# A change to a kernel

A Trainium2 kernel in raw Bass. Each change is traced through the code before it is run; then its result is given, and at the end why.

## The inputs

From the reference program:

~~~python
D_MODEL = 1024
BATCH = 1
SEQ = 512
DEPTH = 1
D_MIX = 2 * D_MODEL
D_POOL = D_MIX // 2
D_MLSTM = D_MIX - D_POOL
POOL_WINDOWS = (2, 4, 8, 16)
N_POOL_GROUPS = len(POOL_WINDOWS)
POOL_GROUP_DIM = D_POOL // N_POOL_GROUPS
N_HEADS = 4
HEAD_DIM = D_MLSTM // N_HEADS
QKV_BLOCK = 4
N_QKV_BLOCKS = D_MLSTM // QKV_BLOCK
CONV_WIDTH = 5
CHUNK = 128
N_DIRS = 2
EPS = 1e-6
NEG_INF = -1e30
DEPTH_2 = 2
N_MIXERS = 2
HEAD_DIM_2 = 64
ROPE_THETA = 10000.0
NORM_EPS = 1e-6
NSA_HEADS = 16
NSA_KV_HEADS = 4
CMP_LEN = 32
CMP_STRIDE = 16
CMP_HIDDEN = 256
SLC_LEN = 64
SLC_TOPK = 16
WIN_LEN = 512
FORCE_BONUS = 1e4
SLC_Q_CHUNK = 16
NSA_IN_DIM = NSA_HEADS * HEAD_DIM_2 + 6 * NSA_KV_HEADS * HEAD_DIM_2 + 3 * NSA_HEADS
SWA_HEADS = 16
SWA_KV_HEADS = 2
SWA_WINDOW = 128
SWA_IN_DIM = SWA_HEADS * HEAD_DIM_2 + 2 * SWA_KV_HEADS * HEAD_DIM_2
Q_BLOCK = 128
D_FF = 2816
CONV_WIDTH_2 = 3
N_A = (DEPTH_2 + 1) // 2
N_B = DEPTH_2 // 2
_drawn_inputs = setup_inputs
def setup_inputs(seed=0):
    out = dict(first_inputs(seed))
    for name, value in second_inputs(seed + 1).items():
        if name != "x":
            out[name + "_2"] = value
    return out
def setup_inputs(seed=0):
    import zlib
    import numpy as np
    out = dict(_drawn_inputs(seed))
    spreads = {}
    factors = {'conv_b': 3.187,
     'nsa_cmp_pe_2': 6.799,
     'nsa_gate_b_2': 3.787,
     'swa_b_qkv_2': 2.982,
     'swa_sinks_2': 59.28,
     'swa_b_o_2': 23.921,
     'ffn_conv_b_2': 3.977,
     'norm_mix_2': 6.056,
     'norm_ffn_2': 2.712,
     'norm_final_2': 7.768}
    for name, (base, spread) in spreads.items():
        noise = np.random.default_rng([zlib.crc32(name.encode()), seed]).standard_normal(out[name].shape)
        drawn = base * np.exp(spread * noise) if base else spread * noise
        out[name] = __import__('jax').numpy.asarray(drawn.astype(out[name].dtype))
    for name, factor in factors.items():
        out[name] = (out[name] * factor).astype(out[name].dtype)
    return out
~~~

## The kernel

This version passes the check below. Parts that the changes do not touch are left out, as marked.

~~~python
from contextlib import ExitStack
import numpy as np
import concourse.bass as bass
from concourse import mybir
F32 = mybir.dt.float32
F32R = mybir.dt.float32r
BF16 = mybir.dt.bfloat16
ALU = mybir.AluOpType
ACT = mybir.ActivationFunctionType
AX = mybir.AxisListType
P = 128
S = 512
NT = S // P
D = 1024
KT = D // P
# ... lines 16 to 23 left out
DH = 64
# ... lines 25 to 28 left out
FF = 2816
FT = FF // P
FTAPS = 3
RAW = 4
SPL = 2
# ... lines 34 to 36 left out
W0, T0, _w, _t = {}, {}, 0, 0
for _name, _n in STAGES:
    W0[_name], T0[_name] = _w, _t
# ... lines 40 to 59 left out
LAST_TILE = {"wo_pool": KT - 1, "wo_m": KT - 1, "nsa_o": KT - 1, "gu0": 2 * FT - 1, "swa_o": KT - 1, "gu1": 2 * FT - 1}
GATED = ["nsa", "gu0", "swa", "gu1"]
LOW_LAST = [("in", 31)] + [(stage, 1) for stage in GATED] + [("wo_m", 2), ("nsa_o", 2), ("swa", 2), ("swa_o", 2)]
LEFT = [4, 5, 6, 7, 2, 3, 0, 1]
def x_left(stage, k):
    return (KT - 1) * EDGES.index(stage) + k + 1
def last_in_bank(bank, stage, n):
    return max((T0[stage] + j for j in range(n) if BANK[T0[stage] + j] == bank), default=-1)
XST = [("in", 8), ("wo_pool", 8), ("wo_m", 8), ("nsa", 8), ("gu0", 8), ("down0", FT),
       ("swa", 8), ("gu1", 8), ("down1", FT)]
X0, _x = {}, 0
for _name, _n in XST:
    X0[_name] = _x
    _x += _n
COLS, _c = {}, 0
for _name, _n in [("g_in", 8), ("g_out", 8), ("pool_scale", 8), ("conv_w", 40), ("conv_b", 8), ("mh", 8),
                  ("skip", 8), ("b_gates", 1), ("g_mix0", 8), ("g_mix1", 8), ("g_ffn0", 8), ("g_ffn1", 8),
                  ("g_fin", 8), ("b_q", 8), ("b_k", 1), ("b_v", 1), ("b_o", 8), ("fcw0", 3 * FT), ("fcw1", 3 * FT),
                  ("fcb0", FT), ("fcb1", FT), ("pe_k", 32), ("pe_v", 32)]:
# ... lines 79 to 81 left out
NROW = 64
LOW_PARTS = [7, 8, 9, 10]
MERGED = {"nsa_o": 3 * KT, "swa_o": NT * KT + 3 * KT}
MERGED_PARTS = {"nsa_o": (6, 7), "swa_o": (0, 6)}
TURNED = [6, 7, 4, 5, 0, 1, 6, 7]
# ... lines 87 to 92 stand in the diff
def key_tiles(i, swa):
    return range(max(i - 1, 0), i + 1) if swa else range(i + 1)
OUT_DVE = 6
class Steps:
    def __init__(self, eng, sem):
# ... lines 98 to 102 left out
    def wait(self, n=None):
        self.eng.wait_ge(self.sem, self.off + (self.n if n is None else n))
def build(nc, a):
    with ExitStack() as ctx:
        def sb(name, shape, dt=F32):
            return ctx.enter_context(nc.sbuf_tensor("sb_" + name, shape, dt))
        def sem(name):
            return ctx.enter_context(nc.semaphore(name))
        R = sb("resid", [P, KT, S])
        XH = sb("x_hi", [P, KT, S], F32R)
        XL = sb("x_lo", [P, KT, S], F32R)
        raw = sb("raw", [P, RAW, KT, P])
        WH = sb("w_hi", [P, SPL, KT, P], F32R)
        WL = sb("w_lo", [P, SPL, KT, P], F32R)
# ... lines 117 to 119 left out
        ones = sb("ones", [P, P])
# ... lines 121 to 123 left out
        rstd = sb("rstd", [P, S])
        small = sb("small", [P, 160])
        PS = ctx.enter_context(nc.psum_tensor("ps", [P, 8, S], F32))
# ... lines 127 to 129 left out
        def rounded(scope, *parts):
            out, at = [], 0
            for name, start, shape in (*parts, ("end", NA, ())):
                if start > at:
                    scope.enter_context(nc.sbuf_tensor(f"sb_up_to_{parts[0][0]}_{name}", [P, start - at], F32))
# ... lines 135 to 147 left out
        def col(name, k=0):
            return cols[:, COLS[name] + k:COLS[name] + k + 1]
# ... lines 150 to 180 left out
        ACOL = carve(o_nm + S, 8, DH)
# ... lines 182 to 189 left out
        SQ, RMS = carve(0, 2, S), carve(1024, S)
# ... lines 191 to 216 left out
        SX = [carve(o1 + 8192 + 512 * i, HQ, CP) for i in range(2)]
        PTC = [carve(o1 + 10240 + 512 * i, 4, P) for i in range(2)]
        assert o2 + 4416 <= NA
        MID = carve(o, FT, S)
        AP_ = carve(o + 11264, 2, S + 2)
# ... lines 222 to 228 stand in the diff
            own, after = (H_R[:, :, HD * n:HD * (n + 1)] for n in (h, min(h + 1, HEADS - 1)))
            return part(C, h), own, after if h < HEADS - 1 else part(K1_R, 0)
        def map_parts(h):
            n = KEPT[h]
            return K1[:, 2 * h:2 * h + 2], K1_R[:, 2 * n:2 * n + 2], K1_R[:, 2 * h:2 * h + 2]
# ... lines 234 to 240 left out
        eps, warm = small[:, 120:121], small[:, 121:122]
        tok_std, tok_rstd = small[:, 0:4], small[:, 4:8]
# ... lines 243 to 256 left out
        tile_split = sem("tile_split")
        tile_used = sem("tile_used")
        freed = sem("freed")
        xh_ready, xl_ready = sem("xh_ready"), sem("xl_ready")
        x_free = sem("x_free")
        sq_ready, sq_acc, sq_sum, std_ready = sem("sq_ready"), sem("sq_acc"), sem("sq_sum"), sem("std_ready")
        gains_ready, ms_ready = sem("gains_ready"), sem("ms_ready")
        rstd_ready = sem("rstd_ready")
# ... lines 265 to 267 left out
        gained = sem("gained")
        out_d, out_p = sem("out_d"), sem("out_p")
        down_added = sem("down_added")
# ... lines 271 to 304 left out
        ff_conv, ff_silu, mid_ready, down_mm = sem("ff_conv"), sem("ff_silu"), sem("mid_ready"), sem("down_mm")
        out_done = sem("out_done")
        rstd_spread, rstd_copied, sq_pairs = sem("rstd_spread"), sem("rstd_copied"), sem("sq_pairs")
        block = ctx.enter_context(nc.Block())
        def psum(bank, n=S):
            return PS[:, bank, 0:n]
        def xst(name):
            return X0[name]
        @block.sync
        def _(sp):
            def constants():
                for dst, name in ((wqkv, "wqkv"), (bdm, "bdm"), (poolw, "pool_w"),
# ... lines 317 to 319 left out
                    sp.dma_start(dst, a[name]).then_inc(consts_in, 16)
            sp.dma_start(R[:, 0, :], a["x"][:, 0, :]).then_inc(x_in[0], 16)
            sp.dma_start(raw[:, 0], a["w"][stored(0)]).then_inc(raw_in[0], 16)
            for k in (2, 4, 6, 7):
                sp.dma_start(R[:, k, :], a["x"][:, k, :]).then_inc(x_in[k], 16)
            sp.dma_start(raw[:, 1], a["w"][stored(1)]).then_inc(raw_in[1], 16)
            sp.dma_start(cols[:, KT:], a["cols"][:, KT:]).then_inc(cols_in, 16)
            for w in range(2, RAW):
                sp.dma_start(raw[:, w], a["w"][stored(w)]).then_inc(raw_in[w], 16)
            sp.wait_ge(zero_set, 3)
            constants()
            for w in range(RAW, NW):
                if w == RAW:
                    sp.wait_ge(w0_lo, 2)
# ... lines 334 to 343 stand in the diff
            nc.gpsimd.memset(eps, EPS).then_inc(zero_set, 1)
            nc.gpsimd.memset(place_w, 0.0).then_inc(zero_set, 1)
            step = Steps(pool, o_step)
            def attention_out(stage, units, v0, swa):
                def weight(v):
# ... lines 349 to 355 left out
                    spread = lambda x: x.unsqueeze(3).broadcast_to([P, 2, pairs, DH])
                    inv = spread(tot[:, v % 2, :, 0:pairs])
# ... lines 358 to 362 left out
                    nc.gpsimd.tensor_tensor(out, inv, spread(g), ALU.mult).then_inc(w_ready, 1)
# ... lines 364 to 366 left out
                pool.wait_ge(tile_used, W0[stage])
                if not swa:
                    pool.wait_ge(cs_out, 2 * NT)
                for u in range(groups):
# ... lines 371 to 400 left out
                    if swa and u in LOW_PARTS:
# ... lines 402 to 407 left out
                        if part == len(LOW_PARTS) - 1:
                            ins.then_inc(tile_split, 1)
# ... lines 410 to 421 left out
            for w in range(1, NW):
# ... lines 423 to 437 left out
                for stage in GATED:
                    if w == W0[stage] + 1:
                        pool.wait_ge(xl_ready, X0[stage] + KT)
                if w == 1:
                    pool.wait_ge(xl_ready, KT)
                if w == W0["wo_m"] + 1:
                    pool.wait_ge(xl_ready, X0["wo_m"] + KT)
                if w == W0["nsa"] + 2:
                    pool.wait_ge(sq_acc, 7 * 3)
# ... lines 447 to 449 left out
                if w == GATES:
                    nc.gpsimd.tensor_tensor(WH[:, w % SPL, :, DH:DH + 3 * HQ], raw[:, w % RAW, :, 0:3 * HQ],
                                            WH[:, w % SPL, :, 0:3 * HQ].bitcast(F32), ALU.subtract).then_inc(tile_split, 1)
                    continue
                nc.gpsimd.tensor_tensor(WL[:, w % SPL], raw[:, w % RAW], WH[:, w % SPL].bitcast(F32), ALU.subtract
# ... lines 455 to 467 stand in the diff
            act.dma_start(cols[:, 0:KT], a["cols"][:, 0:KT]).then_inc(gain_in, 16)
            for k in (1, 3, 5):
                act.dma_start(R[:, k, :], a["x"][:, k, :]).then_inc(x_in[k], 16)
            act.wait_ge(zero_set, 3)
            nc.scalar.copy(warm, eps)
            def high(w):
# ... lines 474 to 476 left out
                if w >= SPL:
                    act.wait_ge(tile_used, w - SPL + 1)
                nc.scalar.copy(WH[:, w % SPL], raw[:, w % RAW]).then_inc(hi_made, 1)
            def square(q, k, ready=None):
                if ready:
                    act.wait_ge(*ready(k))
                if k == 0 and q:
                    act.wait_ge(rstd_ready, q)
                if k >= 3:
                    act.wait_ge(sq_acc, 7 * q + k - 2)
                nc.scalar.activation(SQ[:, k % 2] if k else RMS, R[:, k], ACT.Square).then_inc(sq_ready, 1)
            def times_gain(ready, gain, behind=None, order=range(KT)):
                for n, k in enumerate(order):
                    if behind and k < KT - 1:
                        act.wait_ge(x_free, x_left(behind, k))
                    act.wait_ge(*ready(n))
                    nc.scalar.mul(XH[:, k], R[:, k], col(gain, k)).then_inc(xh_ready, 1)
            def root(q, bank=7):
                nc.scalar.activation(warm, eps, ACT.Sqrt)
                act.wait_ge(sq_sum, q + 1)
                nc.scalar.activation(RMS, psum(bank), ACT.Sqrt, scale=1.0 / D, bias=eps).then_inc(std_ready, 1)
            act.wait_ge(gain_in, 16)
            for k in range(KT):
                act.wait_ge(x_in[k], 16)
                nc.scalar.mul(XH[:, k], R[:, k], col("g_in", k)).then_inc(xh_ready, 1)
                if k == 0:
                    act.wait_ge(raw_in[0], 16)
                    nc.scalar.copy(WH[:, 0, KT // 2:], raw[:, 0, KT // 2:]).then_inc(w0_rest, 1)
# ... lines 505 to 513 left out
            for j in range(1, 32):
                if j == 27:
                    act.wait_ge(pooled_ready, KT)
                    nc.scalar.copy(POOLW_R[:, 1], poolw).then_inc(poolw_hi, 1)
                if j == 31:
                    act.wait_ge(x_low_done, 1)
                    for k in range(KT):
                        nc.scalar.copy(XL[:, k], pooled[:, k]).then_inc(pooled_hi, 1)
                if 3 <= j < 31:
                    high(j + 2)
                if j in (11, 13):
                    n = (j - 11) // 2
                    act.wait_ge(qk_mm, n + 1)
                    nc.scalar.copy(QK[:, 4 * n:4 * n + 4].rearrange("p k a b -> p (k a b)"), psum(7)).then_inc(qk_out, 1)
# ... lines 528 to 538 left out
            act.wait_ge(tile_used, W0["wo_pool"])
            for k in range(KT):
                act.wait_ge(yp_ready, k + 1)
                nc.scalar.copy(XH[:, k], SZ[:, k]).then_inc(xh_ready, 1)
# ... lines 543 to 571 left out
            def decay(h, j):
                act.wait_ge(wd_ready, 2 * (h + 1))
                for d in range(2):
# ... lines 575 to 577 left out
                    bias = ACOL[:, j, 32 * d + h:32 * d + h + 1]
# ... lines 579 to 659 left out
            def compressed_tokens(tokens):
                for n in tokens:
                    for hh in range(2):
# ... lines 663 to 665 left out
                        nc.scalar.activation(out[:, hh, :, 0:CMP], tok[:, :, n % 16, n // 16:n // 16 + CMP], ACT.Identity,
                                             bias=cols[half, COLS["pe_v"] + n:COLS["pe_v"] + n + 1]).then_inc(xv_ready, 1)
# ... lines 668 to 728 left out
            def attention(units, v0, swa, last_query=None):
                def exps(v):
# ... lines 731 to 734 left out
                    for hh in range(2):
                        act.wait_ge(nmax, 2 * v + hh + 1)
                        for r in range(pairs):
                            ins = nc.scalar.activation(PE_[:, v % 2, hh, n * r:n * (r + 1)],
                                                       PS[:, 2 + 2 * (v % 2) + hh, n * r:n * (r + 1)], ACT.Exp, scale=-1.0,
                                                       bias=nmr[:, v % 4, hh, r:r + 1],
# ... lines 741 to 756 left out
                last = v0 + len(units)
# ... lines 758 to 781 left out
            def ffn(layer, q):
                w0, wd = W0[f"gu{layer}"], W0[f"down{layer}"]
# ... lines 784 to 787 left out
                def silu(f):
                    act.wait_ge(ff_conv, layer * FT + f + 1)
                    nc.scalar.activation(SA[:, f % 2], CV[:, f % 2], ACT.Silu).then_inc(ff_silu, 1)
                high(w0 + 3)
                def hidden_high(f):
                    act.wait_ge(mid_ready, layer * FT + f + 1)
                    nc.scalar.copy(XH[:, f % 4], MID[:, f]).then_inc(xh_ready, 1)
                for f in range(1, FT):
                    high(w0 + 2 * f + 2)
                    if f == FT - 1:
                        for n in range(4):
                            act.wait_ge(x_free, x_left(f"gu{layer}", n))
# ... lines 800 to 804 left out
                for f in range(FT):
                    if f < FT - 1:
                        high(wd + f + 2)
                    if f == 6 and layer == 0:
                        act.wait_ge(xl_ready, X0["down0"] + 4)
                        for dst, name in ((cs, "cos"), (sn, "sin")):
                            act.dma_start(dst, a[name]).then_inc(consts_in, 16)
                    if f + 4 < FT:
                        act.wait_ge(tile_used, wd + f + 1)
# ... lines 814 to 826 left out
            nc.scalar.activation(warm, eps, ACT.Sqrt)
            high(W0["swa"] + 4)
            act.wait_ge(sq_sum, 4 + 1)
            nc.scalar.activation(RMS, psum(7), ACT.Sqrt, scale=1.0 / D, bias=eps).then_inc(std_ready, 1)
            def add_bias(j):
                if j in (0, 9):
                    act.wait_ge(freed, T0["swa"] + j + 1)
                    b, bias = TB[:, j // 9], col("b_v") if j == 0 else b_last
                else:
                    act.wait_ge(q_scaled, j)
                    b, bias = psum(BANK[T0["swa"] + j]), col("b_k") if j == 1 else col("b_q", j - 2)
                nc.scalar.activation(b, b, ACT.Identity, bias=bias).then_inc(qb_ready, 1)
# ... lines 839 to 846 left out
            nc.scalar.copy(VS[:, :, 0:2, 0:DH], values).then_inc(tok_out, 1)
            act.wait_ge(sink_ready, 1)
            nc.scalar.activation(VW[:, :, 0:2, 0:DH], values, ACT.Copy, scale=but_first).then_inc(tok_out, 1)
# ... lines 850 to 854 left out
                if v == 0:
                    add_bias(9)
                else:
                    high(W0["swa"] + 11)
            attention(SWA_UNITS, len(NSA_UNITS), True, last_query)
# ... lines 860 to 882 stand in the diff
            def split_rest(x, gain, order=range(KT), at=0):
                for n, k in enumerate(order):
                    dve.wait_ge(xh_ready, X0[x] + at + n + 1)
                    nc.vector.scalar_tensor_tensor(XL[:, k], R[:, k], col(gain, k), XH[:, k].bitcast(F32),
                                                   ALU.mult, ALU.subtract).then_inc(xl_ready, 1)
            def add_square(q, k):
                dve.wait_ge(sq_ready, 8 * q + k + 1)
                if 7 * q + k > 1:
                    dve.wait_ge(sq_acc, 7 * q + k - 1)
                nc.vector.tensor_tensor(RMS, RMS, SQ[:, k % 2], ALU.add).then_inc(sq_acc, 1)
            def add_two_squares(k):
                for n, total in enumerate((RMS, rstd[:])):
                    dve.wait_ge(sq_ready, 8 + 2 * k + n + 1)
                    dve.wait_ge(sq_acc, 7 + max(2 * (k - 2) + n + 1, 0))
                    nc.vector.tensor_tensor(total, total, SQ[:, n], ALU.add).then_inc(sq_acc, 1)
            def inverse(q, out):
                dve.wait_ge(std_ready, q + 1)
                nc.vector.reciprocal(out, RMS).then_inc(rstd_ready, 1)
                dve.wait_ge(rstd_ready, q + 1)
            def product(stage, j):
                dve.wait_ge(tile_used, W0[stage] + j + 1)
                return BANK[T0[stage] + j]
            def lo(stage, k, src):
                dve.wait_ge(xh_ready, X0[stage] + k + 1)
                nc.vector.tensor_tensor(XL[:, k], src, XH[:, k].bitcast(F32), ALU.subtract).then_inc(xl_ready, 1)
            def add_residual(stage, bias=None, tiles=range(KT), behind=None):
                for k in tiles:
                    b = product(stage, k)
                    if bias:
                        ins = nc.vector.scalar_tensor_tensor(R[:, k], psum(b), col(bias, k), R[:, k], ALU.add, ALU.add)
                    else:
                        ins = nc.vector.tensor_tensor(R[:, k], psum(b), R[:, k], ALU.add)
# ... lines 915 to 917 left out
            def norm_tile(k, gain, by):
                nc.vector.scalar_tensor_tensor(R[:, k], R[:, k], col(gain, k), by, ALU.mult, ALU.mult).then_inc(normed, 1)
            dve.wait_ge(raw_in[0], 16)
            halves = (slice(0, KT // 2), slice(KT // 2, KT))
            nc.vector.tensor_copy(WH[:, 0, halves[0]], raw[:, 0, halves[0]]).then_inc(w0_hi, 1)
            dve.wait_ge(gain_in, 16)
            for ks, made in zip(halves, (w0_hi, w0_rest)):
                dve.wait_ge(made, 1)
                nc.vector.tensor_tensor(WL[:, 0, ks], raw[:, 0, ks], WH[:, 0, ks].bitcast(F32), ALU.subtract).then_inc(w0_lo, 1)
# ... lines 927 to 955 left out
            def conv_tile(p, j):
                b = product("in", p)
                nc.vector.tensor_tensor(U[:, j, UPAD:UPAD + S], psum(b), rstd[:], ALU.mult).then_inc(freed, 1)
# ... lines 959 to 1300 left out
            def attention(units, v0, swa, queries=None):
# ... lines 1302 to 1342 left out
                last = v0 + len(units)
# ... lines 1344 to 1367 left out
            def masks_and_sinks():
                step.mark(nc.vector.tensor_scalar(but_first, ident[:, 0:1], -1.0, 1.0, ALU.mult, ALU.add))
                step.mark(nc.vector.tensor_copy(banded[:, 1:P], masks[:, 2, 1:]))
                step.mark(nc.vector.tensor_copy(banded[:, P:2 * P], masks[:, 1]))
                step.mark(nc.vector.memset(banded[:, 0:1], 0.0))
                left, (rest0, rest1) = rows[:, 48:64], (sink_rest[:, 0], sink_rest[:, 1])
                step.mark(nc.vector.memset(oneb[:], 1.0))
                step.mark(nc.vector.tensor_tensor(sink_at, ident[:, 0:3], ident[:, DH:DH + 3], ALU.add))
                for n, rest in enumerate((rest0, rest1, None)):
                    step.mark(nc.vector.tensor_copy(sink_parts[:, n], left))
                    step.wait()
                    if rest is not None:
                        step.mark(nc.vector.tensor_tensor(rest, left, sink_parts[:, n], ALU.subtract))
                        step.wait()
                        left = rest
                step.mark(nc.vector.tensor_scalar(sink_rows[:], sink_parts[:, 0], sink_at[:, 0:1], None, ALU.mult))
                step.wait()
                step.mark(nc.vector.scalar_tensor_tensor(sink_rows[:], sink_parts[:, 1], sink_at[:, 1:2], sink_rows[:], ALU.mult, ALU.add))
                step.wait()
                nc.vector.scalar_tensor_tensor(sink_rows[:], sink_parts[:, 2], sink_at[:, 2:3], sink_rows[:], ALU.mult, ALU.add
                                               ).then_inc(sink_ready, 1)
            def ffn(layer):
                st, t0 = f"gu{layer}", T0[f"gu{layer}"]
                fcw = cols[:, COLS[f"fcw{layer}"]:COLS[f"fcw{layer}"] + 3 * FT]
                fcb = cols[:, COLS[f"fcb{layer}"]:COLS[f"fcb{layer}"] + FT]
                step.mark(nc.vector.memset(AP_[:, :, 0:2], 0.0))
                step.wait()
                def rest(f):
                    dve.wait_ge(xh_ready, X0[f"down{layer}"] + f + 1)
                    nc.vector.tensor_tensor(XL[:, f % 4], MID[:, f], XH[:, f % 4].bitcast(F32), ALU.subtract).then_inc(xl_ready, 1)
                def hidden(f):
                    b = f % 2
                    w = [fcw[:, t * FT + f:t * FT + f + 1] for t in range(3)]
                    bias = fcb[:, f:f + 1]
                    bank = product(st, 2 * f)
                    nc.vector.tensor_tensor(AP_[:, b, 2:2 + S], psum(bank), rstd[:], ALU.mult).then_inc(freed, 1)
                    dve.wait_ge(freed, t0 + 2 * f + 1)
                    step.mark(nc.vector.tensor_scalar(CV[:, b], AP_[:, b, 0:S], w[0], bias, ALU.mult, ALU.add))
                    step.wait()
                    step.mark(nc.vector.scalar_tensor_tensor(CV[:, b], AP_[:, b, 1:1 + S], w[1], CV[:, b], ALU.mult, ALU.add))
                    step.wait()
                    nc.vector.scalar_tensor_tensor(CV[:, b], AP_[:, b, 2:2 + S], w[2], CV[:, b], ALU.mult, ALU.add
                                                   ).then_inc(ff_conv, 1)
                    if f == FT - 1:
                        rest(0)
                    bank = product(st, 2 * f + 1)
                    nc.vector.tensor_tensor(TU[:, b], psum(bank), rstd[:], ALU.mult).then_inc(freed, 1)
                    dve.wait_ge(freed, t0 + 2 * f + 2)
                    dve.wait_ge(ff_silu, layer * FT + f + 1)
                    nc.vector.tensor_tensor(MID[:, f], TU[:, b], SA[:, b], ALU.mult).then_inc(mid_ready, 1)
                for f in range(FT):
                    hidden(f)
                for f in range(1, 4):
                    rest(f)
# ... lines 1422 to 1429 stand in the diff
                    else:
                        dve.wait_ge(tile_used, W0[f"down{layer}"] + FT)
                    nc.vector.tensor_tensor(R[:, k], psum(k), R[:, k], ALU.add).then_inc(down_added, 1)
            attention(NSA_UNITS, 0, False)
            dve.wait_ge(merged, NT * KT)
# ... lines 1435 to 1443 left out
            inverse(3, rstd[:])
            ffn(0)
            split_rest("swa", "g_mix1", LEFT)
            for k in range(1, KT):
                add_square(4, k)
            inverse(4, rstd[:])
            dve.wait_ge(consts_in, 16 * 20)
            t0 = T0["swa"]
            def scaled(j):
                b = product("swa", j)
                if j == 0:
                    dve.wait_ge(freed, t0)
                    nc.vector.tensor_tensor(TB[:, 0], psum(b), rstd[:], ALU.mult).then_inc(freed, 1)
                elif j == 9:
                    dve.wait_ge(freed, t0 + 9)
                    nc.vector.scalar_tensor_tensor(TB[:, 1], psum(b), float(DH) ** -0.5, rstd[:], ALU.mult, ALU.mult).then_inc(freed, 1)
                else:
                    nc.vector.tensor_tensor(psum(b), psum(b), rstd[:], ALU.mult).then_inc(q_scaled, 1)
# ... lines 1462 to 1473 left out
            step.mark(nc.vector.tensor_scalar(b_last, col("b_q", 7), float(DH) ** -0.5, None, ALU.mult))
# ... lines 1475 to 1481 left out
            add_residual("swa_o", "b_o", tiles=range(KT - 1), behind=lambda k: k and add_square(5, k))
            split_rest("gu1", "g_ffn1", range(5))
            add_residual("swa_o", "b_o", tiles=[KT - 1])
            split_rest("gu1", "g_ffn1", range(5, KT), 5)
            add_square(5, KT - 2)
# ... lines 1487 to 1502 stand in the diff
            def norm(q):
                pe.wait_ge(sq_acc, 7 * (q + 1))
                if q == 0:
                    pe.wait_ge(zero_set, 2)
                mm(psum(7), ones[:], RMS, start=True, stop=True).then_inc(sq_sum, 1)
            def two_norms():
                pe.wait_ge(sq_acc, 7 * 3)
                mm(psum(7), ones[:], RMS, start=True, stop=True).then_inc(sq_sum, 1)
                mm(psum(6), ones[:], rstd[:], start=True, stop=True).then_inc(sq_sum, 1)
# ... lines 1512 to 1514 left out
            def channel_major(stage, j, n):
                w, t = W0[stage] + j, T0[stage] + j
                wait_bank(t)
                pe.wait_ge(*((hi_made, w) if (stage, j) in LOW_LAST else (tile_split, w)))
                s = w % SPL
                order = LEFT if stage == "swa" else range(KT)
                if j == 0 and stage != "in" and stage not in MERGED:
                    for n_, k in enumerate(order):
                        pe.wait_ge(xh_ready, X0[stage] + n_ + 1)
                        mm(psum(BANK[t]), WH[:, s, k], XH[:, k], start=(n_ == 0), stop=False)
                        mm(psum(BANK[t]), WL[:, s, k], XH[:, k], start=False, stop=False)
                    for n_, k in enumerate(order):
                        pe.wait_ge(xl_ready, X0[stage] + n_ + 1)
                        ins = mm(psum(BANK[t]), WH[:, s, k], XL[:, k], start=False, stop=(n_ == KT - 1))
                    ins.then_inc(tile_used, 1)
                    return
                if w == GATES:
                    for x in (XH, XL):
                        for k in range(KT):
                            ins = mm(psum(BANK[t]), WH[:, s, k], x[:, k], start=(x is XH and k == 0), stop=(x is XL and k == KT - 1))
                    ins.then_inc(tile_used, 1)
                    return
                if (stage, j) in LOW_LAST:
                    for x in (XH, XL):
# ... lines 1539 to 1542 left out
                    pe.wait_ge(tile_split, w)
                    for k in range(KT):
                        ins = mm(psum(BANK[t]), WL[:, s, k], XH[:, k], start=False, stop=(k == KT - 1))
                    ins.then_inc(tile_used, 1)
                    return
                for k in range(KT):
                    if j == 0:
                        pe.wait_ge(xh_ready, X0[stage] + k + 1)
                        pe.wait_ge(xl_ready, X0[stage] + k + 1)
# ... lines 1552 to 1557 left out
                ins.then_inc(tile_used, 1)
            def first_tile():
                out = psum(BANK[0])
                def high(k):
                    pe.wait_ge(*((w0_hi, 1) if k < KT // 2 else (w0_rest, 1)))
                    pe.wait_ge(xh_ready, k + 1)
# ... lines 1564 to 1567 left out
                def rest(k):
                    pe.wait_ge(xl_ready, k + 1)
# ... lines 1570 to 1928 left out
            def attention(stage, units, v0, swa, lead=None, last_tile=None):
# ... lines 1930 to 1995 left out
                def output(v, turned):
# ... lines 1997 to 1999 left out
                    if not turned:
                        turn_weight(v, slice(0, P)).then_inc(w_half, 1)
# ... lines 2002 to 2012 left out
                last = v0 + len(units)
# ... lines 2014 to 2025 left out
                for v in range(v0, last):
                    if v + 2 == last and not swa:
                        pe.wait_ge(p_exp, 2 * (last - 1))
# ... lines 2029 to 2032 left out
                    if v + 1 < last:
                        turn(v + 1, None if first else v)
                    if v + 3 < last:
# ... lines 2036 to 2038 left out
                    if not first:
                        output(v, v + 1 < last)
# ... lines 2041 to 2043 left out
                merged_part(stage, 0, range(most, KT))
                merged_part(stage, 1, range(3, KT))
            def ffn(layer, q):
                st, sd = f"gu{layer}", f"down{layer}"
                w0, t0, x0 = W0[st], T0[st], X0[st]
# ... lines 2049 to 2055 stand in the diff
                    if f == 0:
                        for k in order:
                            if last_in_bank(k, st, 2 * FT) >= 0:
                                pe.wait_ge(freed, last_in_bank(k, st, 2 * FT) + 1)
                            mm(psum(k), WH[:, s, k], XH[:, x], start=True, stop=False)
                            mm(psum(k), WL[:, s, k], XH[:, x], start=False, stop=False)
                        pe.wait_ge(xl_ready, xd + 1)
                        for k in order:
                            ins = mm(psum(k), WH[:, s, k], XL[:, x], start=False, stop=False)
                        ins.then_inc(tile_used, 1)
                        continue
                    pe.wait_ge(xl_ready, xd + f + 1)
                    for n, k in enumerate(LEFT if f == FT - 1 else range(KT)):
                        mm(psum(k), WH[:, s, k], XH[:, x], start=False, stop=False)
                        mm(psum(k), WH[:, s, k], XL[:, x], start=False, stop=False)
                        ins = mm(psum(k), WL[:, s, k], XH[:, x], start=False, stop=(f == FT - 1))
                        if f == FT - 1 and n < KT - 1:
                            ins.then_inc(down_mm, 1)
                    ins.then_inc(tile_used, 1)
            pe.wait_ge(cs_arg, NT)
            attention("nsa_o", NSA_UNITS, 0, False, last_chunk)
            pe.wait_ge(o_done, len(NSA_UNITS))
            linear("nsa_o", first=2)
            ffn(0, 3)
            pe.wait_ge(down_added, 2)
            first_two("swa")
            pe.wait_ge(down_added, KT)
            linear("swa", 9, 4, first=2)
            attention("swa_o", SWA_UNITS, len(NSA_UNITS), True, None, lambda: channel_major("swa", 9, 10))
# ... lines 2085 to 2102 stand in the diff
def _vec(v):
    return v.reshape(-1, P).T
_QUADS = [np.arange(16 * q, 16 * q + 16) for q in range(2)]
PERM = np.concatenate([np.concatenate([x, x + 32]) for x in _QUADS])
def _constants():
# ... lines 2108 to 2205 left out
~~~

## The check

Each version is built for the chip and then run in the instruction-level simulator with its race detector on. The run must end, and the outputs must be finite and agree with the reference within bounds. A version can fail by a data race, a semaphore race, a deadlock, NaN or inf, wrong values, a read of memory that it has not written, or a refusal by the build. The simulator fills memory that was never written with NaN and refuses most reads of bytes that still belong to an earlier tile.

## Change 1, to the kernel above

~~~diff
--- before.py
+++ after.py
@@ -87,6 +87,7 @@
 NSA_UNITS = [(c, 1 if i >= 2 else 2, m, i) for i in range(NT) for c in range(0, 8, 1 if i >= 2 else 2) for m in range(2)]
 SWA_UNITS = [(c, 2, 0, i) for cs_, is_ in (((0, 2, 4), (1, 2, 0)), ((6,), (0, 1, 2)), ((0, 2, 4, 6), (3,))) for i in is_ for c in cs_]
 KEPT = {1: 0, 2: 1, 3: 1}
+SIDES = (slice(0, S // 2), slice(S // 2, S))
 HALVES = (slice(0, P // 2), slice(P // 2, P))
 def score_columns(i, swa):
     return P * len(key_tiles(i, swa)) + (1 if swa and i == 0 else 0)
@@ -222,7 +223,7 @@
         CV = carve(o + 12292, 2, S)
         SA = carve(o + 13316, 2, S)
         TU = carve(o + 14340, 2, S)
-        SQ6 = [CV[:, 0], CV[:, 1], SA[:, 0], SA[:, 1]]
+        SQ8 = [CV[:, 0], CV[:, 1], SA[:, 0], SA[:, 1], RMS, SQ[:, 1], SQ[:, 0], TU[:, 0]]
         TB = KW
         def score_parts(h):
             part = lambda x, n: x[:, 2 * n:2 * n + 2].rearrange("p e (a b) -> p (e a) b", b=HD)
@@ -334,10 +335,13 @@
                 else:
                     sp.wait_ge(tile_split, w - RAW)
                 sp.dma_start(raw[:, w % RAW], a["w"][stored(w)]).then_inc(raw_in[w % RAW], 16)
+            for k in range(KT):
+                sp.wait_ge(out_d, k + 1)
+                sp.dma_start(a["out"][:, k, SIDES[0]], R[:, k, SIDES[0]]).then_inc(out_done, 16)
             for k in range(OUT_DVE):
-                sp.wait_ge(out_d, k + 1)
-                sp.dma_start(a["out"][:, k, :], R[:, k, :]).then_inc(out_done, 16)
-            sp.wait_ge(out_done, 16 * KT)
+                sp.wait_ge(out_d, KT + k + 1)
+                sp.dma_start(a["out"][:, k, SIDES[1]], R[:, k, SIDES[1]]).then_inc(out_done, 16)
+            sp.wait_ge(out_done, 16 * 2 * KT)
         @block.gpsimd
         def _(pool):
             nc.gpsimd.memset(ones[:], 1.0).then_inc(zero_set, 1)
@@ -455,13 +459,19 @@
                                         ).then_inc(tile_split, 1)
                 if w == W0["wo_m"]:
                     gated(range(2, 6))
-            for n in (0, 2):
-                pool.wait_ge(sq_ready, 8 * 6 + n + 2)
-                nc.gpsimd.tensor_tensor(SQ6[n], SQ6[n], SQ6[n + 1], ALU.add).then_inc(sq_pairs, 1)
+            for n, m in ((0, 1), (2, 3), (4, 5), (6, 7), (0, 2), (4, 6)):
+                if m == n + 1:
+                    pool.wait_ge(sq_ready, 8 * 6 + m + 1)
+                else:
+                    pool.wait_ge(sq_pairs, m // 2 + 1)
+                nc.gpsimd.tensor_tensor(SQ8[n][:, SIDES[0]], SQ8[n][:, SIDES[0]], SQ8[m][:, SIDES[0]], ALU.add).then_inc(sq_pairs, 1)
+            for n in (0, 2, 4):
+                pool.wait_ge(sq_ready, 8 * 7 + n + 2)
+                nc.gpsimd.tensor_tensor(SQ8[n][:, SIDES[1]], SQ8[n][:, SIDES[1]], SQ8[n + 1][:, SIDES[1]], ALU.add).then_inc(sq_pairs, 1)
             pool.wait_ge(rstd_copied, 1)
             for n, k in enumerate(range(OUT_DVE, KT)):
                 pool.wait_ge(gained, n + 1)
-                nc.gpsimd.tensor_tensor(R[:, k], R[:, k], rstd[:], ALU.mult).then_inc(out_p, 1)
+                nc.gpsimd.tensor_tensor(R[:, k, SIDES[1]], R[:, k, SIDES[1]], rstd[:, SIDES[1]], ALU.mult).then_inc(out_p, 1)
         @block.scalar
         def _(act):
             step = Steps(act, act_step)
@@ -860,23 +870,26 @@
             residual_squares("swa_o", 5)
             times_gain(lambda k: (freed, T0["swa_o"] + k + 1), "g_ffn1", "swa_o")
             ffn(1, 5)
-            for n, k in enumerate(LEFT):
-                act.wait_ge(down_added, KT + n + 1)
-                if n == 7:
-                    act.wait_ge(sq_acc, 7 * 6 + 1)
-                nc.scalar.activation(SQ6[n] if n < 4 else RMS if n == 4 else SQ[:, n % 2], R[:, k], ACT.Square
-                                     ).then_inc(sq_ready, 1)
+            def last_root(side):
+                act.wait_ge(sq_sum, 7 + side)
+                nc.scalar.activation(tok_std[:, 2 * side:2 * side + 2], PS[:, 4 + 2 * side:6 + 2 * side, 0], ACT.Sqrt,
+                                     scale=1.0 / D, bias=eps).then_inc(std_ready, 1)
             nc.scalar.activation(warm, eps, ACT.Sqrt)
-            act.wait_ge(sq_sum, 7)
-            nc.scalar.activation(tok_std, PS[:, 4:8, 0], ACT.Sqrt, scale=1.0 / D, bias=eps).then_inc(std_ready, 1)
-            act.wait_ge(sq_ready, 8 * 7)
+            for side, cols_ in enumerate(SIDES):
+                for n, k in enumerate(LEFT):
+                    act.wait_ge(down_added, KT * (side + 1) + n + 1)
+                    nc.scalar.activation(SQ8[n][:, cols_], R[:, k, cols_], ACT.Square).then_inc(sq_ready, 1)
+                    if side and n == 3:
+                        last_root(0)
+            last_root(1)
+            act.wait_ge(sq_ready, 8 * 8)
             for k in range(OUT_DVE, KT):
-                nc.scalar.mul(R[:, k], R[:, k], col("g_fin", k)).then_inc(gained, 1)
-            act.wait_ge(rstd_spread, 2)
-            nc.scalar.copy(rstd[:], psum(3)).then_inc(rstd_copied, 1)
+                nc.scalar.mul(R[:, k, SIDES[1]], R[:, k, SIDES[1]], col("g_fin", k)).then_inc(gained, 1)
+            act.wait_ge(rstd_spread, 3)
+            nc.scalar.copy(rstd[:, SIDES[1]], PS[:, 3, SIDES[1]]).then_inc(rstd_copied, 1)
             for k in range(OUT_DVE, KT):
                 act.wait_ge(out_p, k - OUT_DVE + 1)
-                act.dma_start(a["out"][:, k, :], R[:, k, :]).then_inc(out_done, 16)
+                act.dma_start(a["out"][:, k, SIDES[1]], R[:, k, SIDES[1]]).then_inc(out_done, 16)
         @block.vector
         def _(dve):
             step = Steps(dve, dve_step)
@@ -1422,8 +1435,9 @@
                 for f in range(FT):
                     if f + 4 < FT:
                         rest(f + 4)
-                if layer == 0:
-                    masks_and_sinks()
+                if layer:
+                    return
+                masks_and_sinks()
                 for n, k in enumerate(LEFT):
                     if n < KT - 1:
                         dve.wait_ge(down_mm, (KT - 1) * layer + n + 1)
@@ -1487,16 +1501,27 @@
             add_square(5, KT - 1)
             inverse(5, rstd[:])
             ffn(1)
-            for k in range(5, KT):
-                dve.wait_ge(sq_ready, 8 * 6 + k + 1)
-                dve.wait_ge(sq_acc, 7 * 6 + k - 5)
-                nc.vector.tensor_tensor(RMS, RMS, SQ[:, k % 2], ALU.add).then_inc(sq_acc, 1)
-            dve.wait_ge(std_ready, 7)
-            nc.vector.reciprocal(tok_rstd, tok_std).then_inc(rstd_ready, 1)
+            def last_inverse(side):
+                dve.wait_ge(std_ready, 7 + side)
+                nc.vector.reciprocal(tok_rstd[:, 2 * side:2 * side + 2], tok_std[:, 2 * side:2 * side + 2]).then_inc(rstd_ready, 1)
+            for side, cols_ in enumerate(SIDES):
+                for n, k in enumerate(LEFT):
+                    dve.wait_ge(down_mm, KT - 1 + KT * side + n + 1)
+                    nc.vector.tensor_tensor(R[:, k, cols_], PS[:, k, cols_], R[:, k, cols_], ALU.add).then_inc(down_added, 1)
+                    if side and n == 3:
+                        last_inverse(0)
             dve.wait_ge(sq_ready, 8 * 7)
             dve.wait_ge(rstd_spread, 1)
+            for k in range(KT):
+                nc.vector.scalar_tensor_tensor(R[:, k, SIDES[0]], R[:, k, SIDES[0]], col("g_fin", k), PS[:, 2, SIDES[0]],
+                                               ALU.mult, ALU.mult).then_inc(out_d, 1)
+                if k == 5:
+                    last_inverse(1)
+            dve.wait_ge(sq_ready, 8 * 8)
+            dve.wait_ge(rstd_spread, 2)
             for k in range(OUT_DVE):
-                nc.vector.scalar_tensor_tensor(R[:, k], R[:, k], col("g_fin", k), psum(2), ALU.mult, ALU.mult).then_inc(out_d, 1)
+                nc.vector.scalar_tensor_tensor(R[:, k, SIDES[1]], R[:, k, SIDES[1]], col("g_fin", k), PS[:, 2, SIDES[1]],
+                                               ALU.mult, ALU.mult).then_inc(out_d, 1)
         @block.tensor
         def _(pe):
             mm = nc.tensor.matmul
@@ -2049,7 +2074,7 @@
                 wd, xd = W0[sd], X0[sd]
                 linear(st, 2 * FT, q)
                 order = sorted(range(KT), key=lambda k: last_in_bank(k, st, 2 * FT))
-                for f in range(FT):
+                for f in range(FT - 2 if layer else FT):
                     s, x = (wd + f) % SPL, f % 4
                     pe.wait_ge(tile_split, wd + f)
                     pe.wait_ge(xh_ready, xd + f + 1)
@@ -2085,18 +2110,43 @@
             pe.wait_ge(o_done, len(NSA_UNITS) + len(SWA_UNITS))
             linear("swa_o", first=2)
             ffn(1, 5)
-            pe.wait_ge(down_added, KT + 4)
-            for n, squares in enumerate((SQ6[0], SQ6[2], RMS)):
-                pe.wait_ge(*((sq_pairs, n + 1) if n < 2 else (sq_acc, 7 * 6 + 3)))
-                for i in range(NT):
-                    ins = mm(PS[:, 4 + i, 0:1], squares[:, P * i:P * (i + 1)], ones[:, 0:1], start=(n == 0), stop=(n == 2))
-            ins.then_inc(sq_sum, 1)
-            pe.wait_ge(rstd_ready, 7)
-            pe.wait_ge(down_added, 2 * KT)
-            for bank in (2, 3):
-                for i in range(NT):
+            def token_sums(side):
+                lists = [(SQ8[0], sq_pairs, 5), (SQ8[4], sq_pairs, 6)] if side == 0 else [
+                    (SQ8[0], sq_pairs, 7), (SQ8[2], sq_pairs, 8), (SQ8[4], sq_pairs, 9), (SQ8[6], sq_ready, 8 * 7 + 7),
+                    (SQ8[7], sq_ready, 8 * 8)]
+                for n, (squares, ready, value) in enumerate(lists):
+                    pe.wait_ge(ready, value)
+                    for i in range(2 * side, 2 * side + 2):
+                        ins = mm(PS[:, 4 + i, 0:1], squares[:, P * i:P * (i + 1)], ones[:, 0:1], start=(n == 0), stop=(n == len(lists) - 1))
+                ins.then_inc(sq_sum, 1)
+            def spread(side, bank):
+                pe.wait_ge(rstd_ready, 7 + side)
+                for i in range(2 * side, 2 * side + 2):
                     ins = nc.tensor.transpose(PS[:, bank, P * i:P * (i + 1)], tok_rstd[:, i:i + 1].broadcast_to([P, P]), ident[:])
                 ins.then_inc(rstd_spread, 1)
+            wd, xd = W0["down1"], X0["down1"]
+            for side, cols_ in enumerate(SIDES):
+                for f in (FT - 2, FT - 1):
+                    s, x = (wd + f) % SPL, f % 4
+                    pe.wait_ge(tile_split, wd + f)
+                    pe.wait_ge(xh_ready, xd + f + 1)
+                    pe.wait_ge(xl_ready, xd + f + 1)
+                    for n, k in enumerate(LEFT):
+                        out = PS[:, k, cols_]
+                        mm(out, WH[:, s, k], XH[:, x, cols_], start=False, stop=False)
+                        mm(out, WH[:, s, k], XL[:, x, cols_], start=False, stop=False)
+                        ins = mm(out, WL[:, s, k], XH[:, x, cols_], start=False, stop=(f == FT - 1))
+                        if f == FT - 1:
+                            ins.then_inc(down_mm, 1)
+                        if side and f == FT - 1 and n == 1:
+                            pe.wait_ge(down_added, 2 * KT)
+                            token_sums(0)
+                        if side and f == FT - 1 and n == 6:
+                            spread(0, 2)
+            token_sums(1)
+            pe.wait_ge(down_added, 3 * KT)
+            spread(1, 2)
+            spread(1, 3)
 def _tiles(w):
     k, m = w.shape
     return np.ascontiguousarray(w.reshape(KT, P, m // P, P).transpose(2, 1, 0, 3))
~~~

### Trace

1. The diff, hunk by hunk.
- `SIDES`: columns 0:256 and 256:512.
- `SQ6` becomes `SQ8`, adding `RMS`, `SQ[:, 1]`, `SQ[:, 0]`, `TU[:, 0]`.
- Sync: 8 side-0 and 6 side-1 stores behind `out_d`; final wait `out_done` 256.
- Pool: 6 side-0 and 3 side-1 adds on `sq_pairs`; final multiply on side 1 only.
- Scalar: 16 half squares on `down_added`, two `last_root`, the bank 3 copy behind `rstd_spread` 3, two stores.
- Vector `ffn`: layer 1 returns before the residual adds.
- Vector tail: 16 half adds `R += PS[:, k, cols_]` on `down_mm`, two `last_inverse`, 8 + 6 scalings from bank 2.
- Tensor `ffn`: layer 1 stops at f = 19.
- Tensor tail: f = 20, 21 per side into banks 0 to 7, `token_sums` into `PS[:, 4 + i, 0:1]`, `spread` into banks 2 and 3.

2. Counts. FT = 2816/128 = 22. Layer 0 leaves `down_mm` at 7 and `down_added` at 8. The tail increments `down_mm` for every n at f = 21: side 0 gives 8..15, side 1 gives 16..23. The vector wait `KT - 1 + KT * side + n + 1` is 8+n and 16+n, which matches. `down_added` then runs 9..16 and 17..24, and the scalar wait `KT * (side + 1) + n + 1` is 9+n and 17+n. `sq_ready` runs 49..56 and 57..64, so the pool's `48 + m + 1` and `56 + n + 2` name the later square of each pair. `out_done` gets 8 + 6 + 2 = 16 DMAs, 256 in all. `out_d` reaches 14 = `KT + 5 + 1`. All these agree.

3. Slots. f = 20 and f = 21 use different `s` (SPL = 2) and x = 0, 1, so both tiles stay resident for both sides. The tail no longer increments `tile_used` for wd+20 and wd+21. The old vector wait on `W0["down1"] + FT` goes with the early return. `high(wd + f + 2)` for f up to 20 waits `tile_used >= w - 1`. The last weight index is settled from the passing loop: `pe.wait_ge(tile_split, wd + f)` uses tiles up to wd+21. The printed scalar loop, taken literally, would reach wd+22 and need `tile_used >= wd + 21`, while the new code stops at wd+20. The head of `high` (lines 474 to 476) is left out, so this stays open as a possible hang.

4. Tensor order, with LEFT = [4, 5, 6, 7, 2, 3, 0, 1]:
- side 0: f = 20 then f = 21, columns 0:256, banks 4, 5, 6, 7, 2, 3, 0, 1;
- side 1, f = 20: columns 256:512, starting at bank 4, behind only `tile_split`, `xh_ready` and `xl_ready` values already met on side 0;
- side 1, f = 21, with `pe.wait_ge(down_added, 2 * KT)` after n = 1.

5. Does the vector engine read a bank while the tensor engine writes it? The vector add n of side 0 reads `PS[:, LEFT[n], 0:256]` once `down_mm >= 8 + n`. Add 0 reads bank 4 after the f = 21 matmuls of bank 4. The tensor engine runs seven more banks, then writes `PS[:, 4, 256:512]` for side 1, f = 20. No line makes that write wait for `down_added >= 9`; the first wait on `down_added` comes 10 bank groups later. The same holds for all eight banks: add 7 reads bank 1 at `down_mm` 15 and nothing holds the side-1 writes into bank 1 at f = 20. The columns are disjoint, but `PS` is `[P, 8, S]` fp32, so 512 columns are one 2 KiB bank and both halves share it, over all four quadrants. The Trainium skill, "PSUM — Partial Sum Buffer", states that two engines on one bank and quadrant collide even at different addresses, and that guards go by bank. In the passing code each add read `psum(k)` after the last matmul to bank k, and later writes waited on `down_added`. The read and write here are unordered on every schedule, even where timing happens to keep them apart: a PSUM bank conflict.

6. The written-bits under `token_sums(0)`. It follows n = 1 of f = 21, side 1, and uses `start=True` on banks 4 and 5. Those two banks have just finished side 1, and matmuls complete in program order, so clearing their bits loses no sum; the data stays. `token_sums(1)` clears banks 6 and 7 after all down matmuls. That suspicion closes on the `n == 1` placement.

7. Banks 4 and 5 again. `token_sums(0)` writes `PS[:, 4, 0:1]` and `PS[:, 5, 0:1]` behind `down_added >= 16` only. The side-1 adds n = 0, 1 read `PS[:, 4, 256:512]` and `PS[:, 5, 256:512]` from `down_mm` 16 and 17, which fire just before. Nothing orders the two, so this is a second same-bank conflict. `last_root(0)` follows the wait `down_added >= 20` and so comes after those reads.

8. Bank 2. `spread(0, 2)` comes after n = 6 and writes columns 0:256 behind `rstd_ready >= 7`. `last_inverse(0)` is issued after vector add n = 3; add n = 4 then reads `PS[:, 2, 256:512]` with no order against the transposes. `spread(1, 2)` waits `rstd_ready >= 8`, given after scaling k = 5, while scalings k = 6, 7 still read `PS[:, 2, 0:256]`. These are two further conflicts. An fp32 transpose clearing bank 2's bits is harmless, since n = 4 finished that bank.

9. Cycles. Tensor waits `sq_pairs` 5, 6, which need side-0 squares only. `spread(0, 2)` needs `rstd_ready` 7, from `std_ready` 7, from `sq_sum` 7 and `down_added` 20, which needs `down_mm` 19, given at n = 3 before n = 6. `last_inverse(1)` needs `token_sums(1)`, which needs `sq_ready` 64 and `down_added` 24, all issued earlier. No cycle is formed.

10. SBUF. Pool add (0, 2) waits `sq_pairs >= 2`; add (4, 6) waits `>= 4`, covering both inputs. Side-1 adds touch columns 256:512 only. `SQ8[7] = TU[:, 0]` was last read at `hidden(20)`, which precedes the vector adds that release the square. Side-0 scaling waits `sq_ready` 56 and side-1 scaling waits 64. `act.wait_ge(sq_ready, 8 * 8)` guards the scalar multiply. The pool reads only `rstd[:, SIDES[1]]`, written by the copy behind `rstd_copied`.

11. Weighing. The possible hang of step 3 rests on unseen lines; `wd + 22` looks past the last tile of the last stage, which the passing code must already handle. The conflicts of steps 5, 7 and 8 rest on printed lines and are unordered on any schedule. The first met is the side-0 read of bank 4 against the side-1, f = 20 matmuls. Byte ranges are disjoint throughout, so a detector working by address alone would let it pass; bank conflicts count in this check. The forecast is a data race on PSUM.

Verdict before the run: it fails with a data race (chance of passing: 30 in 100).

### Result

The version failed with a data race.

~~~text
PsumBankConflict: PSUM bank conflict (core 0): PE WRITE(ps) and the earlier DVE READ(ps) both use PSUM bank 4, partitions 0-31, and nothing orders them: the earlier instruction is DVE instruction #1557 and engine PE is only synchronized with DVE instructions through #1556.
Prior Instruction I-7017 : DVE TensorTensor wait:S[down_mm]>=8 out=[dt.float32@sb_resid_set+2048:[[4096, 128], [1, 256]]] in=[dt.float32@ps_set+2048:[[4096, 128], [1, 256]], dt.float32@sb_resid_set+2048:[[4096, 128], [1, 256]]] op=AluOpType.add  update:S[down_added]++1
Current Instruction I-16546 :  PE Matmult wait:S[xl_ready]>=99 out=[dt.float32@ps_set+2304:[[4096, 128], [1, 256]]] in=[dt.float32r@sb_x_hi_set+256:[[4096, 128], [1, 256]], dt.float32r@sb_w_hi_set+1536:[[2048, 128], [1, 128]]] start_tensor_calc=False stop_tensor_calc=False tile_size=(128, 128) tile_position=(0, 0) 
~~~

## Trying a fix

Step 5 found this fault: I-7017 is the side-0 add on bank 4 (`down_mm` 8), I-16546 the first side-1, f = 20 matmul (`xl_ready` 99 = 78 + 21). The tensor engine needs per-bank `down_added` waits; steps 7 and 8 name three places with the same slip.

~~~diff
--- before.py
+++ after.py
@@ -2134,4 +2134,6 @@
                     for n, k in enumerate(LEFT):
                         out = PS[:, k, cols_]
+                        if side and f == FT - 2:
+                            pe.wait_ge(down_added, KT + n + 1)
                         mm(out, WH[:, s, k], XH[:, x, cols_], start=False, stop=False)
                         mm(out, WH[:, s, k], XL[:, x, cols_], start=False, stop=False)
@@ -2140,10 +2142,12 @@
                             ins.then_inc(down_mm, 1)
                         if side and f == FT - 1 and n == 1:
-                            pe.wait_ge(down_added, 2 * KT)
+                            pe.wait_ge(down_added, 2 * KT + 2)
                             token_sums(0)
                         if side and f == FT - 1 and n == 6:
+                            pe.wait_ge(down_added, 2 * KT + 5)
                             spread(0, 2)
             token_sums(1)
             pe.wait_ge(down_added, 3 * KT)
+            pe.wait_ge(out_d, KT)
             spread(1, 2)
             spread(1, 3)
~~~

Values 9 to 16 order each side-0 read before that bank's side-1 writes; 18, 21 and `out_d` 8 order the reads of banks 4, 5 and 2 before sums and transposes. Each awaited add or scaling needs only `down_mm`, `sq_sum` or `rstd_spread` increments issued earlier on the tensor engine, so no cycle forms. No increment count changes. The remaining risk is a fault in the left-out lines or in the half-bank accumulation that the conflict hid; a pass is likely. Chance of passing: 88 in 100.

The patched version stopped with an error in the simulator.

~~~text
RuntimeError: I-16547: start=False matmul into ps outside an open accumulation group in that PSUM bank (none started, already stopped, or the data belongs to another group): missing start=True?
~~~

### A second try, on top of the first

The conflict of the first try is gone: the run passes its place and meets a fault that it hid. I-16547 is a `start=False` matmul without an open group. I-16546 was the first side-1, f = 20 matmul; one added wait likely shifts it by one. Layer 1 opens each bank's group over 512 columns at f = 0. Side 0 closes it at f = 21 through `stop=(f == FT - 1)`; side 1 then goes on in that bank. The check thus counts the group by bank, and the split loop set it off. Side 1 can be given its own `start=True`; its f = 0 to 19 sums must then first be kept, because that start overwrites. The side-0 add can take all 512 columns into `R`. Leaving the group open would have the vector engine read an unfinished group.

~~~diff
--- before.py
+++ after.py
@@ -1508,5 +1508,6 @@
                 for n, k in enumerate(LEFT):
                     dve.wait_ge(down_mm, KT - 1 + KT * side + n + 1)
-                    nc.vector.tensor_tensor(R[:, k, cols_], PS[:, k, cols_], R[:, k, cols_], ALU.add).then_inc(down_added, 1)
+                    at = cols_ if side else slice(0, S)
+                    nc.vector.tensor_tensor(R[:, k, at], PS[:, k, at], R[:, k, at], ALU.add).then_inc(down_added, 1)
                     if side and n == 3:
                         last_inverse(0)
@@ -2136,5 +2137,5 @@
                         if side and f == FT - 2:
                             pe.wait_ge(down_added, KT + n + 1)
-                        mm(out, WH[:, s, k], XH[:, x, cols_], start=False, stop=False)
+                        mm(out, WH[:, s, k], XH[:, x, cols_], start=(side == 1 and f == FT - 2), stop=False)
                         mm(out, WH[:, s, k], XL[:, x, cols_], start=False, stop=False)
                         ins = mm(out, WL[:, s, k], XH[:, x, cols_], start=False, stop=(f == FT - 1))
~~~

Side 1 now opens a fresh group per bank behind `down_added` 9 to 16, after the full-width add has read f = 0 to 19. The second add supplies f = 20 and 21, so each column is summed once. Its read of `R` follows the first add through `down_added` and `down_mm`. No count or slot changes. The risks are a check on columns 256:512, which no stop matmul wrote, and a fault in later unexecuted lines; both look modest. Chance of passing: 82 in 100.

The patched version passed the check.

The run confirms both patches together under the check; the patched version was not run on a chip. They cure the conflict with needed order, giving up half-width side-0 adds. The waits for 18, 21 and `out_d` 8 were not tested alone. The first forecast's "needs only" is false: side-0 scalings also wait for `sq_ready` 56, and k = 6, 7 follow `last_inverse(1)`, which waits for `std_ready` 8. That `sq_ready` comes from the scalar engine and still closes no cycle.

## Why change 1 failed

The rule that decides the case comes from the message and from the Trainium skill, "PSUM — Partial Sum Buffer": two engines must be ordered per bank and quadrant, even on disjoint columns. In the original kernel each residual add followed its bank's last down matmul, and later writes waited on `down_added`.

The second fault falls under the simulator's group rule: as the message puts it for I-16547, this `start=False` matmul was outside an open group in its bank, and the `stop=True` on half of the bank's columns had closed it. The same skill page gives the stop flag no effect on hardware, where a matmul without start adds wherever the written-bit is set, so this error alone does not show a wrong sum on a chip. The second patch meets this rule of the check; that a chip needs it is not shown. A new start makes the first write to each column overwrite, which is why the earlier sums must be read first.

On a chip an overlap raises `PSUM_COLLISION` and the reader mostly gets wrong data; whether timing brings the overlap is not run.

The trace in hindsight. Step 5 decided it. No step foresaw the second fault: step 6 looked at the written-bits under `token_sums(0)`, and no step asked whether the side-0 stop leaves a group open for side 1.

Steps 3 and 11 rested on the left-out head of `high`; the patched version also gives no `tile_used` for f = 20, 21 and its run ends, so no hang follows.

The conflicts of steps 7 and 8 were not reported, since the run stopped before them. The "only" of step 7 leaves out the waits for `sq_pairs` 5 and 6 inside `token_sums(0)`; they follow side-0 squares alone, so its conflict stands. The patched version orders them: `token_sums(0)` waits for `down_added` 18, `spread(0, 2)` for 21, and `spread(1, 2)` for `out_d` 8.

`token_sums(1)` writes banks 6 and 7, whose side-1 reads are counts 19 and 20, but this is no further conflict. Even in the failing version the tensor engine has already waited for `rstd_ready` 7 in `spread(0, 2)`, and that count follows `std_ready` 7, which `last_root(0)` gives after the scalar wait for `down_added` 20.

To carry over. When a change splits a PSUM bank into column halves so that another engine reads one half while matmuls fill the other, check for each bank that the next tensor write in the same quadrants is ordered after that read, by a wait on the reader's semaphore or through a chain of other waits; disjoint columns give no protection. Check also, for the simulator's group rule, that a stop on one half does not close the group that the other half goes on using.
